# A change to a kernel

A Trainium2 kernel in raw Bass. Each change is traced through the code before it is run; then its result is given, and at the end why.

## The inputs

From the reference program:

~~~python
D_MODEL = 1024
BATCH = 1
SEQ = 256
DEPTH = 1
HEAD_DIM = 64
N_HEADS_FOX = 8
N_HEADS_MOBA = 8
FOX_WIDTH = N_HEADS_FOX * HEAD_DIM
MOBA_WIDTH = N_HEADS_MOBA * HEAD_DIM
MIX_WIDTH = FOX_WIDTH + MOBA_WIDTH
IN_WIDTH = 3 * FOX_WIDTH + 3 * MOBA_WIDTH + N_HEADS_FOX
Q_BLOCK = 128
MOBA_BLOCK = 256
MOBA_TOPK = 3
MOBA_Q_CHUNK = 64
NUM_BUCKETS = 32
MAX_DISTANCE = 128
N_EXPERTS = 32
TOP_K = 4
D_EXPERT = D_MODEL
SWIGLU_LIMIT = 7.0
SWIGLU_ALPHA = 1.702
EXPERT_ROW_BLOCK = 128
RMS_EPS = 1e-6
DEPTH_2 = 2
GRID_W = 64
A_HEADS = 8
A_KV_HEADS = 2
A_GROUPS = A_HEADS // A_KV_HEADS
ROPE_THETA = 10000.0
POOL_WINDOWS = (2, 4, 8, 16)
POOL_GROUP = 128
POOL_WIDTH = POOL_GROUP * len(POOL_WINDOWS)
C_HEADS = 8
NA_ROWS = 8
NA_COLS = 16
A_Q = A_HEADS * HEAD_DIM
A_KV = A_KV_HEADS * HEAD_DIM
C_W = C_HEADS * HEAD_DIM
N_BRANCH = 3
BRANCH_WIDTH = 512
IN_WIDTHS = (A_Q, A_KV, A_KV, POOL_WIDTH, C_W, C_W, C_W, N_BRANCH * D_MODEL)
D_IN = sum(IN_WIDTHS)
D_FF = 2816
CONV_W = 3
def setup_inputs(seed=0):
    out = dict(first_inputs(seed))
    for name, value in second_inputs(seed + 1).items():
        if name != "x":
            out[name + "_2"] = value
    return out
def setup_inputs(seed=0):
    import zlib
    import numpy as np
    out = dict(_drawn_inputs(seed))
    spreads = {}
    factors = {'g_post_ffn': 2.857,
     'b_gate_up': 8.0,
     'b_down': 8.0,
     'qk_norm_q_2': 5.612,
     'qk_norm_k_2': 5.384,
     'conv_b_2': 5.023}
    for name, (base, spread) in spreads.items():
        noise = np.random.default_rng([zlib.crc32(name.encode()), seed]).standard_normal(out[name].shape)
        drawn = base * np.exp(spread * noise) if base else spread * noise
        out[name] = jnp.asarray(drawn.astype(out[name].dtype))
    for name, factor in factors.items():
        out[name] = (out[name] * factor).astype(out[name].dtype)
    return out
~~~

## The kernel

This version passes the check below. Parts that the changes do not touch are left out, as marked.

~~~python
import math
import concourse.bass as bass
import numpy as np
from concourse import mybir
from contextlib import ExitStack
F32 = mybir.dt.float32
F32R = mybir.dt.float32r
I32 = mybir.dt.int32
U32 = mybir.dt.uint32
ALU = mybir.AluOpType
ACT = mybir.ActivationFunctionType
AX_X = mybir.AxisListType.X
P = 128
T = 256
TT = T // P
# ... lines 16 to 18 left out
HEADS, DH = 8, 64
# ... lines 20 to 38 left out
LAYERS = 2
A_KV = 2
GRID_W, GRID_H = 64, T // 64
NA_ROWS, NA_COLS = 8, 16
RPB_ROW = 2 * NA_COLS - 1
RPB_HEAD = (2 * NA_ROWS - 1) * RPB_ROW
# ... lines 45 to 57 left out
def shape_tables():
# ... lines 59 to 65 left out
    col = np.arange(P) % GRID_W
    first = np.clip(col - NA_COLS // 2, 0, GRID_W - NA_COLS)
    key = np.arange(GRID_W)[None, :]
    inside = (key >= first[:, None]) & (key < first[:, None] + NA_COLS)
# ... lines 70 to 81 left out
    for st in range(TT):
        tok = st * P + np.arange(P)
        for pos in (tok // GRID_W, tok % GRID_W):
# ... lines 85 to 117 left out
def halves_slots():
# ... lines 119 to 123 left out
    for l in range(LAYERS):
# ... lines 125 to 159 left out
    def attention(self, s, after_scores, after=None):
        for tt in range(TT):
# ... lines 162 to 185 left out
def plan_first():
# ... lines 187 to 204 left out
    for l in range(LAYERS):
# ... lines 206 to 293 left out
        self.engine, self.semaphore, self.base, self.n = engine, semaphore, 0, 0
# ... lines 295 to 299 left out
        self.before, self.per_turn = (self.base + self.n if i is not None else 0), per_turn
# ... lines 301 to 304 left out
def build(nc, x_in, c_in, w_ada, b_ada, g_pre_mix, g_post_mix, w_in, b_forget, rel_bias, w_out, g_pre_ffn,
          g_post_ffn, w_router, b_router, w_gate_up, b_gate_up, w_down, b_down, norm_mix_pre, norm_mix_post,
          norm_ffn_pre, norm_ffn_post, w_in2, b_gate2, qk_q, qk_k, w_pool, pool_scale, rpb, w_branch, w_out2,
# ... lines 308 to 311 left out
    with ExitStack() as ctx:
        def sb(name, width, dt=F32, parts=P):
            return ctx.enter_context(nc.sbuf_tensor(name, [parts, width], dt))
        def sem(name):
            return ctx.enter_context(nc.semaphore(name))
# ... lines 317 to 404 left out
        slot_tables = little(2 * (BLOCKS + 1))
        slot_token, slot_gate = slot_tables[:, 0:BLOCKS + 1], slot_tables[:, BLOCKS + 1:]
        assert used[0] <= 2040, used
        at = [0]
        def moe(n, memory=qkv):
            a = at[0]
            at[0] += n
            return memory[:, a:a + n]
        xgT = moe(512).rearrange("p (b j s) -> p b j s", b=4, j=2)
        actT = moe(512).rearrange("p (b j s) -> p b j s", b=4, j=2)
        xrow, glu, lin, sig = (moe(512) for _ in range(4))
        bdown, staged_qkv = moe(D)[0:EXPERTS, :], moe(UNIT)
        assert at[0] <= 6144
        brows, act_row = glu, lin
        at[0] = 1280
        posT, gateT = (moe(T, mixT_t)[0:EXPERTS, :] for _ in range(2))
        onehot, sel = moe(BLOCKS + 1, mixT_t)[0:EXPERTS, :], by_tile(moe(TT * CAP, mixT_t))
        assert at[0] <= 2048
        at[0] = 4 * 512
        equal4, equalg = (moe(TT * TOPK * EXPERTS).rearrange("p (t k e) -> p t k e", t=TT, k=TOPK) for _ in range(2))
        begin_diag = moe(EXPERTS)[0:EXPERTS, :]
        at_slot = by_tile(moe(TT * EXPERTS))
        at4 = by_tile(moe(TT * TOPK))
        n_ranks = TT * TOPK
        slot4, block4 = (moe(n_ranks) for _ in range(2))
        done_e, begun_e = (moe(BLOCKS + 1)[0:EXPERTS, :] for _ in range(2))
        assert at[0] <= 6 * 512
        logits4 = moe(T)
        assert at[0] <= 6 * 512
        in_slot = qkv[:, 6 * 512:8 * 512].rearrange("p (r s) -> p r s", r=n_ranks)
        in_block = mixT_t[:, 0:n_ranks * 2 * (BLOCKS + 1)].rearrange("p (r b) -> p r b", r=n_ranks)
        staged_at = [probs_t[:, 0:UNIT], probs_t[:, UNIT:2 * UNIT], hT_t[:, :], const("bands"), staged_qkv, side[:, :]]
        assert len(staged_at) == STAGED and all(a.shape[1] == UNIT for a in staged_at)
        after_picks = table_at["picks"][0]
        assert table_at["causal"] == (after_picks + 512, 512)
        bias_halves = [consts_r[:, after_picks + 512 * i:after_picks + 512 * i + 512] for i in range(2)]
        y_halves = out_r[:, 0:2 * 512].rearrange("p (a n) -> p a n", a=2)
        selT = out_r[:, 1024:1024 + T]
        numbers, token, fold = const("numbers"), const("token"), const("fold")
        slots = numbers[:, 0:CAP]
        blocks, experts = numbers[:, 0:BLOCKS + 1], numbers[:, 0:EXPERTS]
        qk = qkv[:, 0:1280].rearrange("p (t n) -> p t n", t=TT)
        qTa, kTa, va2 = q4(1280), qkv[:, 2304:2816].rearrange("p (g t) -> p g t", g=A_KV), v2(2816, P)
        pu = vc = v2(3072)
        qTc, kTc = q4(4096), q4(5120)
        params = mixT_t[:, 0:LAYERS * 256].rearrange("p (l i n) -> p l i n", l=LAYERS, i=2)
        bias_l = scratch(2048, 4096).rearrange("p (t h k) -> p t h k", t=TT, h=HEADS)
        turned_l = scratch(6144, 4096).rearrange("p (h c q) -> p h c q", h=HEADS, c=TT)
        gqk = scratch(6400, 2 * DH).rearrange("p (i d) -> p i d", i=2)
        wpool = scratch(7040, 512).rearrange("p (g d) -> p g d", g=4)
        diffT = scratch(7552, 1024).rearrange("p (c t) -> p c t", c=4)
        qksq = scratch(8576, 1280).rearrange("p (t n) -> p t n", t=TT)
        rope1 = probs_t[:, 0:1280].rearrange("p (t n) -> p t n", t=TT)
        rope2 = probs_t[:, 1280:2560].rearrange("p (t n) -> p t n", t=TT)
        kdup = probs_t[:, 2560:3072].rearrange("p (t g c d) -> p t g c d", t=TT, g=A_KV, c=2)
        gpost2 = [side[:, 0:1024], side[:, 1024:2048]]
        gates = [qkv[:, 4096:6144], qkv[:, 0:2048], htok_t[:, :]]
        gates = [g.rearrange("p (c t) -> p c t", c=KC) for g in gates]
        merged = gates[0]
        gated_hi, low_1, low_2 = (a[:, :].rearrange("p (c t) -> p c t", t=T) for a in (gated_hi_t, gated_lo_t, gated_lo_rest_t))
        def gated_lo(c, n=None):
            part, at_ = (low_1, c) if c < FT - 12 else (low_2, c - (FT - 12))
            return part[:, at_, :] if n is None else part[:, at_:at_ + n, :]
        conv = [probs_t[:, 512 * i:512 * i + 512].rearrange("p (m t) -> p m t", m=2) for i in range(4)]
        up_rows = [htok_t[:, 512 * j:512 * j + 512].rearrange("p (t n) -> p t n", t=TT) for j in range(3)]
        hT_both = hT_both_t[:, :].rearrange("p (h k t) -> p h k t", h=2, k=KC)
        hT_lo, hT_hi = hT_both[:, 0, :, :], hT_both[:, 1, :, :]
        halves_of = [[split_t[:, (2 * i + j) * UNIT:(2 * i + j + 1) * UNIT] for j in range(2)] for i in range(HALVES)]
        halves_of.append([qkv_r[:, 2048 + j * UNIT:2048 + (j + 1) * UNIT] for j in range(2)])
        halves_of += [[ring_r[:, (a + j) * UNIT:(a + j + 1) * UNIT] for j in range(2)] for a in (7, 9)]
        mixT_hi = ring_r[:, 7 * UNIT:7 * UNIT + 12 * T].rearrange("p (c t) -> p c t", c=12)
        mixT_lo = gated_lo_rest_t[:, :].rearrange("p (c t) -> p c t", c=12)
        half_slot, half_owner = halves_slots()
        squared = [[probs_t[:, 1024 * (2 * tt + i):1024 * (2 * tt + i) + 1024] for i in range(2)] for tt in range(TT)]
        columns, next_columns = sb("columns", COLUMNS), sb("next_columns", COLUMNS)
        qkms, qkr = sb("qkms", TT * (HEADS + A_KV))[:, :], sb("qkr", TT * (HEADS + A_KV))[:, :]
        def columns_of(l):
            return (columns, next_columns)[l]
        def tap(l, first_column, f):
            return columns_of(l)[:, first_column + f:first_column + f + 1]
# ... lines 485 to 491 stand in the diff
        fox_in, vectors_in = sem("fox_in"), sem("vectors_in")
        cleared, cond_rows = sem("cleared"), sem("cond_rows")
        high_first, low_first, out_high, hT_whole = (sem(n) for n in ("high_first", "low_first", "out_high", "hT_whole"))
        landed = [sem(f"landed{s}") for s in range(RING + 4)]
        first_order, first_slot, first_turn, first_held = first_slots()
        landed_moe = [sem(f"landed_moe{s}") for s in range(MOE_UNITS)]
        landed_staged = [sem(f"landed_staged{s}") for s in range(STAGED)]
        bands_in, pick_ready = sem("bands_in"), sem("pick_ready")
        landed_l = [sem(f"landed_l{s}") for s in range(RING_L)]
        high_done, low_done, hT_high = (sem(n) for n in ("high_done", "low_done", "hT_high"))
        unit_done, tile_done = sem("unit_done"), sem("tile_done")
        unit_done_l, tile_done_l = sem("unit_done_l"), sem("tile_done_l")
        bank_free = [sem(f"bank_free{b}") for b in range(8)]
        bank_free_l = [sem(f"bank_free_l{b}") for b in range(8)]
        dve_own, act_own, pool_own = sem("dve_own"), sem("act_own"), sem("pool_own")
        negmax_ready, exp_done, prob_ready = (sem(n) for n in ("negmax_ready", "exp_done", "prob_ready"))
        squares, means, roots = sem("squares"), sem("means"), sem("roots")
        h_ready, fox_ready, scan_in, log_in = sem("h_ready"), sem("fox_ready"), sem("scan_in"), sem("log_in")
        table_out, rpb_out, table_in, x_mid = sem("table_out"), sem("rpb_out"), sem("table_in"), sem("x_mid")
        gates_in, gates_exp, route_ready = sem("gates_in"), sem("gates_exp"), sem("route_ready")
        bias_in = sem("bias_in")
        moe_used = [sem(f"moe_used{s}") for s in range(MOE_UNITS)]
        sel_ready, gathered, xrow_ready, xg_turned, xg_ready = (sem(n) for n in ("sel_ready", "gathered", "xrow_ready", "xg_turned", "xg_ready"))
        begins_ready, in_slot_ready, slots_filled, slots_ready, sums_clear = (
            sem(n) for n in ("begins_ready", "in_slot_ready", "slots_filled", "slots_ready", "sums_clear"))
        bias_high, bias_ready, y_high = sem("bias_high"), sem("bias_ready"), sem("y_high")
# ... lines 518 to 530 stand in the diff
            def __init__(self):
                self.n = {}
            def __call__(self, s):
                self.n[id(s)] = self.n.get(id(s), 0) + 1
                return self.n[id(s)]
        def full(name):
            job = JF[name]
            return (unit_done if name in UNIT_TILES else tile_done), job[2]
        def full_l(name, l):
            job = JL[name]
            if name in UNIT_TILES_L:
                return unit_done_l, l * N_UNITS + job[2]
            return tile_done_l, l * N_TILES + job[2]
        def emptied(name):
            return bank_free[JF[name][0]], JF[name][1] + 1
        def emptied_l(name, l):
            b, use, _ = JL[name]
            return bank_free_l[b], l * layer.uses[b] + (use + 2)
        UNIT_TILES = {f"ada{r}" for r in range(3)} | set(IN1) | {f"mix{j}" for j in range(4)}
        UNIT_TILES_L = set(IN2) | {f"branch{u}{i}" for u in range(6) for i in range(2)}
        UNIT_TILES_L |= {f"{n}{j}" for n in ("mix", "down") for j in range(4)}
        UNIT_TILES_L |= set(UP_ROWS) | {n + part for n in IN2[11:] + UP_NAMES[3:] for part in "ab"}
        def up_part(bank, j, m):
            return bank(UP_NAMES[j])[:, m * T:m * T + T] if j < 3 else bank(UP_NAMES[j] + "ab"[m])[:, T:2 * T]
        def unit_at(slot):
            return ring[:, slot * UNIT:(slot + 1) * UNIT]
        def landed_unit(u, l):
            return landed_l[u % RING_L], l * (16 * N_UNITS // RING_L) + 16 * (u // RING_L + 1)
        def low_half_done(u, l):
            return low_done, l * len(SPLIT) + (SPLIT.index(u) + 1)
        def split_halves(u, l):
            return halves_of[half_slot[l, u]]
        def first_landed(u):
            return landed[first_slot[u]], 16 * first_turn[u]
        def first_unit(u):
            s = first_slot[u]
            return unit_at(s) if s < RING else (const("bands"), qkv[:, 0:UNIT], side[:, :], htok_t[:, :])[s - RING]
        def first_halves(u):
            n = SPLIT_1.index(u)
            high = MOE_UNITS - HALVES + n % HALVES if n < len(IN1) else MOE_UNITS - OUT_UNITS + n - len(IN1)
            return [ring_r[:, slot * UNIT:(slot + 1) * UNIT] for slot in (high, first_slot[u])]
        def rows_unit(slot):
            return unit_at(slot).rearrange("p (k n) -> p k n", k=2)
        @block.sync
        def _(sp):
            w_in_v = w_in[0].rearrange("(k p) n -> p k n", p=P)
            w_out_v = w_out[0].rearrange("(k p) n -> p k n", p=P)
            sources = [w_ada[0, P * k:P * k + P, 0:UNIT] for k in range(KC)]
            sources += [w_in_v[:, :, 256 * u:256 * u + 256] for u in range(len(IN1))]
            sources += [w_ada[0, P * k:P * k + P, UNIT:2 * UNIT] for k in range(KC)]
            ada2 = [w_ada[0, P * k:P * k + P, 2 * UNIT:3 * UNIT] for k in range(KC)]
            out_sources = [w_out_v[:, 2 * u:2 * u + 2, :] for u in range(OUT_UNITS)]
            sources += ada2[:KC // 2] + out_sources[:2] + ada2[KC // 2:] + out_sources[2:]
            for u in first_order:
                source = sources[u]
                if u == 4:
                    sp.dma_start(x, x_in[0].rearrange("(t p) d -> p t d", p=P)).then_inc(x_in_sem, 16)
                if first_held[u] is not None:
                    sp.wait_ge(unit_done, first_held[u] + 1)
                elif u == 26:
                    sp.wait_ge(unit_done, KC + len(IN1))
                elif u == 27:
                    sp.wait_ge(*full("ascore17"))
                elif u == 29:
                    sp.wait_ge(*full("h3"))
                shape = first_unit(u) if len(source.shape) == 2 else first_unit(u).rearrange(
                    "p (k n) -> p k n", k=source.shape[1])
                sp.dma_start(shape, source).then_inc(landed[first_slot[u]], 16)
            def hidden_rows(e):
                return w_gate_up[0, bass.ds(e, 1)].rearrange("e (k p) n -> (e p) k n", p=P)
            def load_staged(e, u):
                sp.dma_start(staged_at[u], hidden_rows(e)[:, u, :]).then_inc(landed_staged[u], 16)
            def load_unit(e, u):
                if u < KC:
                    sp.dma_start(unit_at(u), hidden_rows(e)[:, u, :]).then_inc(landed_moe[u], 16)
                else:
                    wdn = w_down[0, bass.ds(e, 1)].rearrange("e (v p c) n -> (e p) v (c n)", p=P, c=2)
                    sp.dma_start(unit_at(u), wdn[:, u - KC, :]).then_inc(landed_moe[u], 16)
            def blocks_before(e):
                return sp.value_load(lists[0:1, bass.ds(BLOCKS + e, 1)], min_val=1, max_val=BLOCKS)
# ... lines 611 to 655 left out
            for l in range(LAYERS):
# ... lines 657 to 668 left out
                for u, source in enumerate(order):
# ... lines 670 to 678 left out
                    sp.dma_start(unit_at(u % RING_L).rearrange("p (k n) -> p k n", k=source.shape[1]), source)\
                        .then_inc(landed_l[u % RING_L], 16)
            for tt in range(TT):
                sp.wait_ge(layer_in, TT * LAYERS + tt + 1)
                sp.dma_start(out[0, P * tt:P * tt + P, :], x[:, tt, :]).then_inc(out_done, 16)
            sp.wait_ge(out_done, 16 * TT)
        @block.tensor
        def _(pe):
# ... lines 687 to 894 left out
            pe.wait_ge(columns_in, 16 * LAYERS * COLUMNS_IN)
            for l in range(LAYERS):
# ... lines 897 to 1085 left out
            with pe.Fori(1, n_blocks) as i:
                e = pe.value_load(lists[0:1, bass.ds(i, 1)], min_val=0, max_val=EXPERTS - 1)
                rows_block(i, e, False)
            pe.wait_ge(bdown_in, 16)
# ... lines 1090 to 1092 left out
            for l in range(LAYERS):
# ... lines 1094 to 1166 left out
        def _(dve):
# ... lines 1168 to 1246 left out
            def shift(to):
                return lambda row, half: dve.tensor_copy(to[:, half], row)
            def gain(to, g):
                return lambda row, half: dve.scalar_tensor_tensor(out=to[:, half], in0=row, scalar=1.0,
                                                                  in1=g[:, half], op0=ALU.add, op1=ALU.mult)
            def gate(to, g):
                return lambda row, half: dve.tensor_tensor(to[:, half], row, g[:, half], ALU.mult)
# ... lines 1254 to 1294 left out
            for l, to in enumerate((columns, next_columns)):
                await_full(f"columns{l}")
                leave(dve.tensor_copy(to[:, :], bank(f"columns{l}")[:, 0:COLUMNS]), f"columns{l}")
# ... lines 1298 to 1450 left out
            with dve.Fori(0, n_blocks) as i:
                own.loop(i, 2)
                dve.wait_ge(gathered, i + 1)
                select(bass.ds(i + 1, 1))
# ... lines 1455 to 1464 left out
                dve.tensor_scalar(selT, numbers, 1.0, slot_token[:, bass.ds(i, 1)], ALU.add, ALU.is_equal)
                dve.wait_ge(y_high, i + 1)
                for half in range(2):
                    here, there = (slice(CAP * a, CAP * a + CAP) for a in (half, 1 - half))
                    last = dve.scalar_tensor_tensor(out=y_halves[there, half, :], in0=banks[6][here, :],
                                                    scalar=slot_gate[here, bass.ds(i, 1)],
# ... lines 1471 to 1527 left out
            for l in range(LAYERS):
# ... lines 1529 to 1601 left out
                dve.wait_ge(bias_masked, l + 1)
                keep_scores("c", lambda tt, h: bias_l[:, tt, h, :])
# ... lines 1604 to 1669 left out
        def _(act):
# ... lines 1671 to 1679 left out
            def copy(name, to, scale=1.0, width=512):
                await_full(name)
                source = bank(name)[0:to.shape[0], 0:width]
                if len(to.shape) == 3:
                    source = source.rearrange("p (a b) -> p a b", a=to.shape[1])
                leave(act.activation(to, source, ACT.Copy, scale=scale), name)
# ... lines 1686 to 1710 left out
            def squares_of(tt, sources):
                to = htok[:, tt, :] if state["l"] is None else squared[tt][0]
                for half in range(2):
                    act.activation(to[:, 512 * half:512 * half + 512], sources[half], ACT.Square, scale=D ** -0.5,
# ... lines 1715 to 1724 left out
            def pre_root(tt, signal):
                act.wait_ge(signal, seen(signal))
                to = qkv[:, 2048 + 1024 * tt:3072 + 1024 * tt] if state["l"] is None else squared[tt][1]
                own(act.activation(to, x[:, tt, :], ACT.Square, scale=D ** -0.5, accum_out=meansq[:, tt:tt + 1]))
                tile_root(tt)
            act.dma_start(crow, c_in[0].rearrange("(k p) -> k p", p=P)).then_inc(cond_in, 16)
# ... lines 1731 to 1733 left out
            act.dma_start(gpre_m, g_pre_mix[0].partition_broadcast(P)).then_inc(gpre_in, 16)
            act.wait_ge(cond_in, 16)
# ... lines 1736 to 1752 left out
            def projections(names, views):
                for n in names:
                    i = int(n[-1])
                    to = views[n[:-1]]
                    if n[0] == "v":
                        copy(n, to[:, :, 256 * i:256 * i + 256])
                    else:
                        copy(n, to[:, 2 * i:2 * i + 2, :], scale=QK_SCALE if n[0] == "q" else 1.0)
# ... lines 1761 to 1826 left out
            def rows_high(i):
                act.wait_ge(down_done, i + 1)
                for half in range(2):
                    here = slice(CAP * half, CAP * half + CAP)
                    last = act.activation(y_halves[here, half, :], banks[6][here, :], ACT.Copy,
                                          scale=slot_gate[here, bass.ds(i, 1)])
# ... lines 1833 to 1857 left out
            def copy_low(name, to):
                await_full(name + "a")
                for m, part in enumerate("ab"):
                    last = act.activation(to(m), bank(name + part)[:, 0:T], ACT.Copy)
                last.then_inc(low_copied, 1)
            for l in range(LAYERS):
# ... lines 1864 to 1962 left out
                post_root(1)
                take_high(l, FIRST_UP + 2)
                pre_root(1, x_mid)
                turn_high("g", 1, c_ffn)
                for j, n in enumerate(UP_ROWS):
                    copy(n, up_rows[j])
                    take_high(l, FIRST_UP + 3 + j)
                def gelu(c):
                    for n in [f"gate{c}"] if c == 0 else [f"gate{c}{part}" for part in "ab"]:
                        act.wait_ge(*emptied_l(n, l))
                    cv = conv[2 * (c % 2) + 1]
                    act.activation(cv, cv, ACT.Gelu_apprx_tanh).then_inc(gelu_ready, 1)
                for c in range(UPAIRS):
                    if c >= 2:
                        act.wait_ge(conv_ready, l * (UPAIRS - 1) + (c - 1))
                    for half, name in enumerate(("val", "gate")):
                        n = f"{name}{c}"
                        j = 2 * c + half
                        if j < 3:
                            await_full(n)
                        else:
                            copy_low(n, lambda m: conv[j % 4][:, m, :])
                            take_high(l, FIRST_UP + j + 3)
                            act.wait_ge(summed, seen(summed))
                        for m in range(2):
                            f = FT * half + 2 * c + m
                            last = act.activation(conv[j % 4][:, m, :], up_part(bank, j, m), ACT.Identity, scale=tap(l, 44, f),
                                                  bias=c_bias[:, f:f + 1])
                        last.then_inc(conv_in, 1)
                        if c and half == 0:
                            gelu(c - 1)
                gelu(UPAIRS - 1)
                act.activation(spare, eps, ACT.Sqrt)
                take_high(l, *range(FIRST_DOWN + 3, N_UNITS))
            for tt in range(TT):
                layer_squares("down", tt)
                post_root(tt)
        @block.gpsimd
        def _(pool):
            own = Chain(pool, pool_own)
            def along(a, layer_):
                return a[layer_].rearrange("(f p) -> f p", p=P)
            for layer_ in range(LAYERS):
                conv_rows = conv_w[layer_].rearrange("c (f p) -> (c f) p", p=P)
                loads = [((0, 88), 0, conv_rows[0:88, :]), ((88, 112), 0, along(b_gate2, layer_)),
                         ((112, 120), 0, along(norm_mix_pre, layer_)), ((120, 128), 0, along(norm_ffn_pre, layer_)),
                         ((0, 44), 1, conv_rows[88:132, :]), ((44, 88), 1, along(conv_b, layer_)),
                         ((88, 92), 1, along(pool_scale, layer_))]
                assert len(loads) == COLUMNS_IN
                for rows, i, source in loads:
                    pool.dma_start(params[slice(*rows), layer_, i, :], source).then_inc(columns_in, 16)
            pool.wait_ge(cleared, 1)
            pool.wait_ge(unit_done, KC - 2)
            early = sum(table_at[n][1] for n in ("ident", "ones", "picks"))
            w_f = w_in[0].rearrange("(k p) n -> p k n", p=P)[:, :, 6 * MIX:6 * MIX + HEADS]
            masks, rest = slice(early, bands_from), slice(bands_from + bands_n, shape_table.shape[1])
            loads = [(consts[:, masks], shape_table[:, masks]), (consts[:, rest], shape_table[:, rest]),
                     (wf, w_f), (rel33[0:BUCKETS, :], rel_bias),
                     *[(bforget[group, :], b_forget[0].rearrange("(h a) -> h a", a=1)) for group in fox_groups]]
            assert 16 * len(loads) == SMALL_IN
            for to, source in loads:
                pool.dma_start(to, source).then_inc(small_in, 16)
            for j in range(4):
                pool.wait_ge(*emptied(f"h{j}"))
            pool.tensor_tensor(hT, hT1_hi.bitcast(F32), hT1_lo.bitcast(F32), ALU.add).then_inc(hT_whole, 1)
            pool.dma_start(side[0:FOX_ROWS, :], fox_table).then_inc(fox_in, 16)
            pool.wait_ge(*emptied("table"))
            pool.dma_start(distance_rows, trow).then_inc(table_out, 16)
            pool.wait_ge(table_out, 16)
            pool.dma_start(distances.rearrange("q h d -> q (h d)"),
                           distance_rows.rearrange("h d -> (h d)").partition_broadcast(P)).then_inc(table_out, 16)
            pool.wait_ge(table_out, 32)
            for tt in range(TT):
                pitch = HEADS * 2 * T
                keys = keys_of(tt, None)
                shifted = bass.AP(distances.tensor, T - 1 - P * tt, [[pitch - 1, P], [2 * T, HEADS], [1, keys]])
                pool.dma_start(tables[:, tt, :, 0:keys], shifted).then_inc(table_in, 16)
            loads = [(gpost_m, g_post_mix[0].partition_broadcast(P)), (gpre_f, g_pre_ffn[0].partition_broadcast(P)),
                     (gpost_f, g_post_ffn[0].partition_broadcast(P)),
                     (wrt, w_router[0].rearrange("(k p) e -> p k e", p=P)), (brt, b_router[0].partition_broadcast(P))]
# ... lines 2043 to 2061 stand in the diff
            pool.tensor_copy(bias_halves[0], brows).then_inc(bias_high, 1)
            pool.wait_ge(bias_high, 1)
            pool.tensor_tensor(bias_halves[1], brows, bias_halves[0].bitcast(F32), ALU.subtract).then_inc(bias_ready, 1)
            def pick_rows(rows):
                pool.tensor_copy(pick_r[:, 0:4 * CAP].rearrange("p (r s) -> p r s", r=4),
                                 ident[:, rows].unsqueeze(2).broadcast_to([P, 4, CAP])).then_inc(pick_ready, 1)
            pool.wait_ge(*full("logits"))
            pool.wait_ge(bias_ready, 1)
            pick_rows(slice(0, 4))
            pool.wait_ge(*emptied("list"))
            with pool.Fori(1, EXPERTS) as e:
                blocks_before = pool.value_load(lists[0:1, bass.ds(BLOCKS + e, 1)], min_val=1, max_val=BLOCKS)
                landings = pool.snap(16 * e)
                pool.wait_ge(moe_used[0], blocks_before)
                pool.tensor_tensor(passed[:, STAGED:], zeros[:, 0:1], zeros[:, 0:1], ALU.add)
                pick_rows(bass.ds(4 * e, 4))
                for u in range(STAGED):
                    pool.wait_ge(landed_moe[u], 16)
                    pool.wait_ge(landed_staged[u], landings)
                    pool.wait_ge(moe_used[u], blocks_before)
                    pool.tensor_tensor(passed[:, u:u + 1], zeros[:, 0:1], zeros[:, 0:1], ALU.add)
                    pool.tensor_copy(unit_at(u), staged_at[u]).then_inc(landed_moe[u], 1)
                pool.wait_ge(landed_moe[STAGED - 1], e + 16)
# ... lines 2085 to 2091 stand in the diff
                         (gqk[:, 1, :], qk_k[l].partition_broadcast(P)),
                         (wpool, w_pool[l].rearrange("g c d -> c g d"))]
                assert len(loads) == PARAMS_IN
                for to, source in loads:
                    pool.dma_start(to, source).then_inc(params_in, 16)
                pool.wait_ge(unit_done_l, l * N_UNITS + EARLY)
# ... lines 2098 to 2109 stand in the diff
                            [P, GRID_H, GRID_W]), ALU.add)
                last.then_inc(bias_masked, 1)
                for c in range(UPAIRS):
                    pool.wait_ge(gelu_ready, l * UPAIRS + (c + 1))
                    value, gate = conv[2 * (c % 2)], conv[2 * (c % 2) + 1]
                    high = gated_hi[:, 2 * c:2 * c + 2, :]
                    own(pool.tensor_tensor(high, value, gate, ALU.mult))
                    own(pool.tensor_tensor(value, value, gate, ALU.mult))
                    pool.tensor_tensor(gated_lo(2 * c, 2), value, high.bitcast(F32), ALU.subtract)\
                        .then_inc(conv_ready if c < UPAIRS - 1 else gated_ready, 1)
_INS = ["x", "c", "w_ada", "b_ada", "g_pre_mix", "g_post_mix", "w_in", "b_forget", "rel_bias", "w_out", "g_pre_ffn",
        "g_post_ffn", "w_router", "b_router", "w_gate_up", "b_gate_up", "w_down", "b_down", "norm_mix_pre_2",
        "norm_mix_post_2", "norm_ffn_pre_2", "norm_ffn_post_2", "w_in_2", "b_gate_2", "qk_norm_q_2", "qk_norm_k_2",
        "w_pool_2", "pool_scale_2", "rpb_2", "w_branch_2", "w_out_2", "w_up_2", "conv_w_2", "conv_b_2", "w_down_2"]
def kernel(**inputs):
    import concourse.bacc as bacc
    from concourse.bass_utils import run_bass_kernel_spmd
    nc = bacc.Bacc("TRN2", target_bir_lowering=False, num_devices=1)
    table, table_at, fox = shape_tables()
    arrays, args = {}, []
    for name in _INS:
        arrays[f"in_{name}"] = np.ascontiguousarray(inputs[name])
    arrays["shape_table"], arrays["fox_table"] = table, fox
    for name, a in arrays.items():
        args.append(nc.dram_tensor(name, a.shape, mybir.dt.from_np(a.dtype), kind="ExternalInput").ap())
    args.append(nc.dram_tensor("out_x", (1, T, D), F32, kind="ExternalOutput").ap())
    build(nc, *args, table_at)
    return run_bass_kernel_spmd(nc, [arrays], core_ids=[0]).results[0]["out_x"]
~~~

## The check

Each version is built for the chip and then run in the instruction-level simulator with its race detector on. The run must end, and the outputs must be finite and agree with the reference within bounds. A version can fail by a data race, a semaphore race, a deadlock, NaN or inf, wrong values, a read of memory that it has not written, or a refusal by the build. The simulator fills memory that was never written with NaN and refuses most reads of bytes that still belong to an earlier tile.

## Change 1, to the kernel above

~~~diff
--- before.py
+++ after.py
@@ -485,7 +485,6 @@
         distance_rows = nc.dram_tensor("distance_rows", (HEADS, 2 * T), F32, kind="Internal").ap()
         distances = nc.dram_tensor("distances", (P, HEADS, 2 * T), F32, kind="Internal").ap()
         rpb_copies = nc.dram_tensor("rpb_copies", (LAYERS, GRID_W, HEADS * RPB_HEAD), F32, kind="Internal").ap()
-        neighbours = nc.dram_tensor("neighbours", (LAYERS, P, TT, HEADS, T), F32, kind="Internal").ap()
         banks = [ctx.enter_context(nc.psum_tensor(f"bank{b}", [P, 512], F32)) for b in range(8)]
         consts_in, bada_in, gpre_in, small_in, x_in_sem = sem("consts_in"), sem("bada_in"), sem("gpre_in"), sem("small_in"), sem("x_in")
         columns_in, forget_in = sem("columns_in"), sem("forget_in")
@@ -518,13 +517,13 @@
         clamped, sig_ready, act_ready, act_turned, actT_ready = (sem(n) for n in ("clamped", "sig_ready", "act_ready", "act_turned", "actT_ready"))
         y_ready, moe_done, tile_rows = sem("y_ready"), sem("moe_done"), sem("tile_rows")
         layer_in, params_in, gpost_in = sem("layer_in"), sem("params_in"), sem("gpost_in")
-        bias_l_in, bias_masked = sem("bias_l_in"), sem("bias_masked")
+        bias_l_in, bias_masked = [sem(f"bias_l_in{tt}") for tt in range(TT)], sem("bias_masked")
         mixed_high, mixed_low, summed, low_copied, gated = (
             sem(n) for n in ("mixed_high", "mixed_low", "summed", "low_copied", "gated"))
         merged_sum, merged_high, hT_chunk = sem("merged_sum"), sem("merged_high"), sem("hT_chunk")
         qk_means, rope_ready, branch_ready, gated_ready = sem("qk_means"), sem("rope_ready"), sem("branch_ready"), sem("gated_ready")
         conv_in, conv_ready, gelu_ready = sem("conv_in"), sem("conv_ready"), sem("gelu_ready")
-        out_done, cond_in, bdown_in, neighbours_out = (sem(n) for n in ("out_done", "cond_in", "bdown_in", "neighbours_out"))
+        out_done, cond_in, bdown_in = (sem(n) for n in ("out_done", "cond_in", "bdown_in"))
         hidden_done, down_done = moe_used[KC - 1], moe_used[MOE_UNITS - 1]
         block = ctx.enter_context(nc.Block())
         class Seen:
@@ -2043,19 +2042,6 @@
             assert 16 * len(loads) == VECTORS_IN
             for to, source in loads:
                 pool.dma_start(to, source).then_inc(vectors_in, 16)
-            for layer_ in range(LAYERS):
-                pool.dma_start(rpb_copies[layer_], rpb[layer_].rearrange("h r c -> (h r c)").partition_broadcast(GRID_W))\
-                    .then_inc(rpb_out, 16)
-            pool.wait_ge(rpb_out, 16 * LAYERS)
-            pitch = HEADS * RPB_HEAD
-            for layer_ in range(LAYERS):
-                for r in range(GRID_H):
-                    for rk in range(GRID_H):
-                        start = layer_ * GRID_W * pitch + (rk - r + NA_ROWS - 1) * RPB_ROW + NA_COLS - 1
-                        source = bass.AP(rpb_copies.tensor, start, [[pitch - 1, GRID_W], [RPB_HEAD, HEADS], [1, GRID_W]])
-                        to = neighbours[layer_, GRID_W * (r % 2):GRID_W * (r % 2) + GRID_W, r // 2, :,
-                                        GRID_W * rk:GRID_W * rk + GRID_W]
-                        pool.dma_start(to, source).then_inc(neighbours_out, 16)
             pool.wait_ge(h_ready, 3)
             pool.dma_start(brows, b_gate_up[0].rearrange("e (r n) -> (e r) n", r=4)).then_inc(bias_in, 16)
             pool.wait_ge(bias_in, 16)
@@ -2085,7 +2071,10 @@
             pool.wait_ge(landed_moe[STAGED - 1], 16 + EXPERTS - 1)
             pool.dma_start(bdown, b_down[0]).then_inc(bdown_in, 16)
             pool.dma_start(const("bands"), shape_table[:, bands_from:bands_from + bands_n]).then_inc(bands_in, 16)
-            pool.wait_ge(neighbours_out, 16 * LAYERS * GRID_H * GRID_H)
+            for layer_ in range(LAYERS):
+                pool.dma_start(rpb_copies[layer_], rpb[layer_].rearrange("h r c -> (h r c)").partition_broadcast(GRID_W))\
+                    .then_inc(rpb_out, 16)
+            pool.wait_ge(rpb_out, 16 * LAYERS)
             for l in range(LAYERS):
                 pool.wait_ge(layer_in, TT * l + TT)
                 loads = [(gqk[:, 0, :], qk_q[l].partition_broadcast(P)),
@@ -2098,12 +2087,18 @@
                 posts = [(gpost2[0], norm_mix_post[l].partition_broadcast(P)),
                          (gpost2[1], norm_ffn_post[l].partition_broadcast(P))]
                 assert len(posts) == GPOST_IN
-                pool.dma_start(bias_l.rearrange("p t h k -> p (t h k)"),
-                               neighbours[l].rearrange("p t h k -> p (t h k)")).then_inc(bias_l_in, 16)
+                pitch = HEADS * RPB_HEAD
+                for tt in range(TT):
+                    for r in (2 * tt, 2 * tt + 1):
+                        for rk in range(GRID_H):
+                            start = l * GRID_W * pitch + (rk - r + NA_ROWS - 1) * RPB_ROW + NA_COLS - 1
+                            source = bass.AP(rpb_copies.tensor, start, [[pitch - 1, GRID_W], [RPB_HEAD, HEADS], [1, GRID_W]])
+                            to = bias_l[GRID_W * (r % 2):GRID_W * (r % 2) + GRID_W, tt, :, GRID_W * rk:GRID_W * rk + GRID_W]
+                            pool.dma_start(to, source).then_inc(bias_l_in[tt], 16)
                 for to, source in posts:
                     pool.dma_start(to, source).then_inc(gpost_in, 16)
-                pool.wait_ge(bias_l_in, 16 * (l + 1))
                 for tt in range(TT):
+                    pool.wait_ge(bias_l_in[tt], 16 * 2 * GRID_H * (l + 1))
                     for h in range(HEADS):
                         piece = bias_l[:, tt, h, :].rearrange("p (r c) -> p r c", c=GRID_W)
                         last = pool.tensor_tensor(piece, piece, const("window").unsqueeze(1).broadcast_to(
~~~

### Trace

1. The diff, hunk by hunk.
   - Hunk 1 removes the DRAM tensor `neighbours`; `rpb_copies` [2, 64, HEADS*RPB_HEAD] stays.
   - Hunk 2 turns `bias_l_in` into a list of two semaphores and drops `neighbours_out`.
   - Hunk 3 removes from the early pool code the two `rpb_copies` broadcasts, the wait on `rpb_out`, and 32 DRAM-to-DRAM DMAs into `neighbours`.
   - Hunk 4 replaces the wait on `neighbours_out` with the two broadcasts and the `rpb_out` wait, after the expert loop.
   - Hunk 5 replaces one DMA into `bias_l` per layer with 16 DMAs straight from `rpb_copies`, 8 per `tt`, and recomputes `pitch`.
   - In the same hunk the single wait on `bias_l_in` becomes one per `tt`, with target `16 * 2 * GRID_H * (l + 1)`.

2. Names. Does anything printed still use `neighbours` or `neighbours_out`? The printed remainder has no use. `bias_l_in` appears in the printed code only in its declaration and in the changed pool lines; vector waits on `bias_masked`. Any use in left-out lines is not visible. The semaphore count changes by +2 - 1 - 1 = 0, so the 256-semaphore limit sees no growth.

3. Constants. T = 256, GRID_W = 64, so GRID_H = 4. NA_ROWS = 8, NA_COLS = 16, RPB_ROW = 31, RPB_HEAD = 15*31 = 465. HEADS = 8, pitch = 3720. `pitch` was earlier assigned `HEADS * 2 * T` in the pool function for the distances; it is assigned anew before each use here, so no stale value enters.

4. Source indices. For l=0, tt=0, r=0, rk=0: start = 7*31+15 = 232. Row q reads 232 + 3719q + 465h + k, which is copy row q at offset 232 - q + 465h + k. With q=63, k=0, h=0 the offset is 169; with q=0, k=63, h=7 it is 232+3255+63 = 3550 < 3720. Lowest start is rk-r = -3: 4*31+15 = 139, and 139-63 = 76, still nonnegative. Highest is rk-r = 3: 10*31+15 = 325, and 325+3255+63 = 3643 < 3720. Layer 1 adds 64*3720 = 238080, the layer pitch. All accesses stay inside rows the broadcasts wrote, and the formula is unchanged from the removed code.

5. Destination coverage. tt=0 takes r = 0, 1; tt=1 takes r = 2, 3, matching the former `r // 2`. Partitions are 64*(r%2) to +64; columns 64*rk to +64 for rk 0..3; all heads. Each tt thus gets 2*4 = 8 DMAs that fill [128, 8, 256] with no overlap. The slice shape is [64, 8, 64], equal to the source [64, 8, 64]. `bias_l` is a scratch view `p (t h k)`, 2*8*256 = 4096 columns. Dim 0 steps one SBUF partition and later dims stay in the row, so the partition rule of the DMA page is met.

6. Are the DMA forms legal? A source with partition step 3719 and inner runs of 64 contiguous floats is DRAM side; the pool already builds the same form for `shifted`, which lands in SBUF `tables`. The dtype is F32 on both sides provided `scratch` gives F32; its definition is left out. The removed load and the pool's masking operated on the same view. Runs of 64 floats are 256 bytes, 64*8 = 512 descriptors a DMA. Sixteen DMAs make 8192 elements over 16 engines. The Trainium skill names a descriptor overflow on the Pool queue's carveout but gives no count that this would exceed; the removed 32 DMAs had the same 512 runs each on the same queue. Now they are split 16 per layer.

7. Semaphore values. Each `bias_l_in[tt]` receives 8 increments of 16 per layer: 128 in layer 0 and 256 after layer 1. The wait asks 16*2*4*(l+1) = 128, then 256. The totals match, so neither deadlock nor an early pass arises from the count. Could another increment meet it? All eight DMAs of the layer are required for the full total, so no partial completion passes. Layer 1's increments cannot arrive before layer 0's waits have passed, since pool issues layer 1 after them, in its own program order. Layer 0's waits demand the full 128, so the two layers never share an outstanding count.

8. `rpb_out` wait. Two broadcasts add 32; wait is 16*2 = 32. Does any other printed line use `rpb_out`? Only these. The sixteen reads are issued by the same pool after the wait, so DRAM bytes have landed. In DRAM there is no prior reader of `rpb_copies` to conflict with.

9. Is the region `bias_l` free when the DMAs write? `bias_l` is `scratch(2048, 4096)`. The old single DMA wrote the whole of it at exactly this place, after `layer_in` and `unit_done_l >= l * N_UNITS + EARLY`. No wait between that point and the new DMAs was moved, and the written bytes are the same set. Unlike the old form, a removed wait could have ordered something: `neighbours_out` was raised only by DRAM-to-DRAM DMAs, so likely no SBUF access hung on it.

10. Removed early `rpb_out` wait. Between the `vectors_in` loads and `pool.wait_ge(h_ready, 3)`, pool used to pause for 32. Does something rely on that pause? The next instruction waits `h_ready` and loads `brows` (= `glu`, inside `qkv`). The pause waited for the two DRAM broadcasts; it said nothing of other engines. Any ordering for `brows` comes from `h_ready`, which remains.

11. Masking and release. For tt=0, pool waits 128 on `bias_l_in[0]`, then does eight in-place adds on `bias_l[:, 0, h, :]`. Meanwhile tt=1's DMAs write `bias_l[:, 1]`, columns 2048 to 4095 of the view, disjoint from tt=0's 0 to 2047. Then tt=1 waits on its own semaphore. `last.then_inc(bias_masked, 1)` fires on the final add. Vector waits `bias_masked >= l + 1` and reads both tiles; only the last of 16 adds signals, as before. A GpSimd instruction may start on one core before another core finishes its share, but that lag existed across the same 16 adds, and each core works its own partitions; the last add's completion needs all cores, each of which runs its adds in sequence.

12. Posts. The `gpost2` loads go to `side`, now queued after 16 DMAs rather than one; `gpost_in` counts remain GPOST_IN. Their destination was formerly issued before the bias wait and still is. `const("window")` is loaded by `small_in`; its wait is not in the moved lines.

13. Weighing. The riskiest new access is the direct DMA into `bias_l` slices beside pool's adds on tt=0; the disjoint `tt` slices and the separate semaphores at 128 and 256 close it. The moved `rpb_copies` write is closed by the `rpb_out` wait for 32. No fault is found in the printed lines; the forecast is a pass, with the residue on left-out lines.

Verdict before the run: it passes the check (chance of passing: 88 in 100).

### Result

The version passed the check.

## Why change 1 passed

A near version failed with a semaphore race:

~~~text
SemaphoreRace: Pool (I-11380) waits for semaphore $228 bias_l_in >= 128, which can be met by Pool (I-11361) (incremented it to 16), Pool (I-11362) (incremented it to 32), Pool (I-11363) (incremented it to 48), Pool (I-11364) (incremented it to 64), Pool (I-11365) (incremented it to 80), Pool (I-11366) (incremented it to 96), Pool (I-11367) (incremented it to 112), Pool (I-11368) (incremented it to 128) and also by Pool (I-11369) (incremented it to 144), Pool (I-11370) (incremented it to 160), Pool (I-11371) (incremented it to 176), Pool (I-11372) (incremented it to 192), Pool (I-11373) (incremented it to 208), Pool (I-11374) (incremented it to 224), Pool (I-11375) (incremented it to 240), Po [cut]
~~~

From that version to this one:

~~~diff
--- before.py
+++ after.py
@@ -518,5 +518,5 @@
         y_ready, moe_done, tile_rows = sem("y_ready"), sem("moe_done"), sem("tile_rows")
         layer_in, params_in, gpost_in = sem("layer_in"), sem("params_in"), sem("gpost_in")
-        bias_l_in, bias_masked = sem("bias_l_in"), sem("bias_masked")
+        bias_l_in, bias_masked = [sem(f"bias_l_in{tt}") for tt in range(TT)], sem("bias_masked")
         mixed_high, mixed_low, summed, low_copied, gated = (
             sem(n) for n in ("mixed_high", "mixed_low", "summed", "low_copied", "gated"))
@@ -2095,9 +2095,9 @@
                             source = bass.AP(rpb_copies.tensor, start, [[pitch - 1, GRID_W], [RPB_HEAD, HEADS], [1, GRID_W]])
                             to = bias_l[GRID_W * (r % 2):GRID_W * (r % 2) + GRID_W, tt, :, GRID_W * rk:GRID_W * rk + GRID_W]
-                            pool.dma_start(to, source).then_inc(bias_l_in, 16)
+                            pool.dma_start(to, source).then_inc(bias_l_in[tt], 16)
                 for to, source in posts:
                     pool.dma_start(to, source).then_inc(gpost_in, 16)
                 for tt in range(TT):
-                    pool.wait_ge(bias_l_in, 16 * GRID_H * (GRID_H * l + 2 * tt + 2))
+                    pool.wait_ge(bias_l_in[tt], 16 * 2 * GRID_H * (l + 1))
                     for h in range(HEADS):
                         piece = bias_l[:, tt, h, :].rearrange("p (r c) -> p r c", c=GRID_W)
~~~

The riskiest place is the wait before the masking of `bias_l[:, 0]`. All 16 DMAs of a layer are issued before it, 8 per `tt`, and DMA completions are not ordered.

In the near version all 16 raised one `bias_l_in`, and the first wait asked `16 * GRID_H * (GRID_H * l + 2 * tt + 2)` = 128 for l = 0, tt = 0. The message says 128 can be met by I-11361 to I-11368, the eight listed up to 128, and also by I-11369 onward, which by the order of the code are the tt = 1 DMAs. Increments from tt = 1 could then fill the count while a tt = 0 piece is still landing.

This version writes `.then_inc(bias_l_in[tt], 16)` and waits `pool.wait_ge(bias_l_in[tt], 16 * 2 * GRID_H * (l + 1))`. Each semaphore gets 2*4 = 8 DMAs, 128 per layer, so 128 and then 256 need every DMA of that tile issued so far. Layer 1's DMAs are issued by pool after layer 0's waits.

The deciding rule is in the Trainium skill's page on DMA bandwidth and descriptors: engines finish independently, and two DMAs in flight sharing a semaphore can satisfy a wait before the earlier one has landed. The message applies the same rule.

The trace in hindsight. The forecast was right. Step 7 decided it: "All eight DMAs of the layer are required for the full total" holds per semaphore, since a layer has 16 DMAs and each `bias_l_in[tt]` counts 8. Step 11 adds the disjoint `tt` slices and step 13 names the separate semaphores.

Step 6 is false in "Sixteen DMAs make 8192 elements over 16 engines": 16 × 512 = 8192 is the count of 64-float runs; the elements are 16 × 64 × 8 × 64 = 524288.

Steps 2, 6, 12 and 13 leaned on left-out lines: other uses of the names, `scratch`, and the wait for the window table. The pass settles these for the simulator; descriptor room on a chip is not run.

To carry over. When one DMA is split into groups that are waited for separately while all are in flight, check that each group raises its own semaphore and that each wait asks for the full total issued on it so far.
